# A change to a kernel

A Trainium2 kernel in raw Bass. Each change is traced through the code before it is run; then its result is given, and at the end why.

## The inputs

From the reference program:

~~~python
D_MODEL = 1024
BATCH = 1
SEQ = 512
DEPTH = 1
CHUNK = 64
Q_BLOCK = 128
MIX_WIDTH = D_MODEL
POOL_WIDTH = MIX_WIDTH // 2
POOL_WINDOWS = (2, 4, 8, 16)
POOL_GROUPS = len(POOL_WINDOWS)
POOL_GROUP_DIM = POOL_WIDTH // POOL_GROUPS
ATTN_WIDTH = MIX_WIDTH - POOL_WIDTH
DIFF_HEAD_DIM = 64
V_HEAD_DIM = 2 * DIFF_HEAD_DIM
N_DIFF_HEADS = ATTN_WIDTH // V_HEAD_DIM
IN_WIDTH = POOL_WIDTH + 3 * ATTN_WIDTH
D_FF = 2816
CONV_WIDTH = 3
ROPE_THETA = 10000.0
EPS = 1e-6
PLE_DIM = 256
ATT_HEADS = 8
ATT_HEAD_DIM = 64
KV_LATENT = 128
IDX_HEADS = 8
IDX_HEAD_DIM = 64
TOPK_MAX = 256
ATT_SCALE = ATT_HEAD_DIM ** -0.5
IDX_W_SCALE = (IDX_HEADS ** -0.5) * (IDX_HEAD_DIM ** -0.5)
REL_BUCKETS = 32
REL_MAX_DIST = 128
HG_HEADS = 4
HG_KEY_DIM = 128
HG_VAL_DIM = 128
ATT_WIDTH = ATT_HEADS * ATT_HEAD_DIM
IDX_Q_WIDTH = IDX_HEADS * IDX_HEAD_DIM
HG_KW = HG_HEADS * HG_KEY_DIM
HG_VW = HG_HEADS * HG_VAL_DIM
N_IN = sum(IN_SPLITS)
_drawn_inputs = setup_inputs
def setup_inputs(seed=0):
    out = dict(first_inputs(seed))
    for name, value in second_inputs(seed + 1).items():
        if name != "x":
            out[name + "_2"] = value
    return out
def setup_inputs(seed=0):
    import zlib
    import numpy as np
    out = dict(_drawn_inputs(seed))
    spreads = {}
    factors = {'lambda_k2': 6.949,
     'conv_b': 2.762,
     'rel_bias_2': 4.572,
     'kv_norm_g_2': 3.614,
     'kidx_norm_g_2': 3.128,
     'b_gate_2': 8.0,
     'ffn2_pre_g_2': 2.889,
     'ffn2_post_g_2': 4.305,
     'ple_pre_g_2': 18.262,
     'hgrn_lb_2': 3.087,
     'hgrn_norm_g_2': 4.877,
     'ple_post_g_2': 3.143}
    for name, (base, spread) in spreads.items():
        noise = np.random.default_rng([zlib.crc32(name.encode()), seed]).standard_normal(out[name].shape)
        drawn = base * np.exp(spread * noise) if base else spread * noise
        out[name] = __import__('jax').numpy.asarray(drawn.astype(out[name].dtype))
    for name, factor in factors.items():
        out[name] = (out[name] * factor).astype(out[name].dtype)
    return out
~~~

## The kernel

This version passes the check below. Parts that the changes do not touch are left out, as marked.

~~~python
from contextlib import ExitStack
import numpy as np
import concourse.bass as bass
from concourse import mybir
F32 = mybir.dt.float32
F32R = mybir.dt.float32r
BF16 = mybir.dt.bfloat16
I32 = mybir.dt.int32
ALU = mybir.AluOpType
ACT = mybir.ActivationFunctionType
AX_X = mybir.AxisListType.X
P = 128
T = 512
D = 1024
DC = D // P
FF = 2816
FC = FF // P
QB = T // P
EPS = 1e-6
HEADS = 4
# ... lines 21 to 26 left out
WINDOWS = (2, 4, 8, 16)
# ... lines 28 to 34 left out
BANKS = 4
DOWN_ORDER = [2 * j + half for half in range(2) for j in range(4)]
AUX_BANKS = 3
# ... lines 38 to 52 left out
TILES1 = [(kind, h) for h in range(HEADS) for kind in "qkv"] + [("p", g) for g in range(len(WINDOWS))]
LEAD1 = 3
LEAD2 = TILES2.index("gate0") + 4
STAGES = (("proj1", 16, DC), ("wo", DC, DC), ("up1", 2 * FC, DC), ("down1", 2 * DC, DOWN_CHUNKS),
# ... lines 57 to 65 left out
EARLY = {UNIT[name][0] + 3 for name in ("proj1", "wo", "up1", "up2", "proj2", "branch", "out", "up3", "ple")}
EARLY |= {UNIT["ple"][0] + i for i in (1, 2)}
BLOCKS_OF = [c for _, n, c in STAGES for _i in range(n)]
def spread(first_tile, end_tile, rates):
    steps, at, end = [], first_tile * DC, end_tile * DC
    for rate in rates:
        pieces, left = [], min(rate, end - at)
        while left:
            n = min(left, DC - at % DC)
            pieces.append((at // DC, at % DC, at % DC + n))
            at, left = at + n, left - n
        steps.append(pieces)
    assert at == end, (at, end)
    return steps
# ... lines 80 to 82 left out
FILL1 = spread(LEAD1, len(TILES1), [7] * ATT_STEPS)
# ... lines 84 to 88 left out
FILL2 = spread(LEAD2, len(TILES2), _rates + [
    _left * (e + 1) // HGRN_STEPS - _left * e // HGRN_STEPS for e in range(HGRN_STEPS)])
TILE = {}
_uses = [0] * (BANKS + AUX_BANKS)
# ... lines 93 to 95 left out
def _tiles(name, first, end, over=BANKS, start=0):
    for i in range(first, end):
        _tile(name, i, start + i % over)
_tiles("proj1", 0, 16, 3)
_tiles("attn", 0, HEADS, 1, 3)
_tiles("wo", 0, DC)
_tiles("up1", 0, AUX_BANKS, AUX_BANKS, BANKS)
_tiles("up1", AUX_BANKS, 2 * FC)
_tiles("down1", 0, DC)
_tiles("up2", 0, AUX_BANKS, AUX_BANKS, BANKS)
_tiles("up2", AUX_BANKS, 2 * FC)
_tiles("down2", 0, DC)
_tiles("proj2", 0, TILES2.index("gate0"))
_tiles("proj2", TILES2.index("gate0"), len(TILES2), 2)
# ... lines 110 to 116 stand in the diff
_tiles("pproj", 0, DC)
_tiles("ple", 0, DC)
AUX = {}
def _aux(*name):
    AUX[name] = len(AUX)
# ... lines 122 to 141 left out
for _g in range(len(WINDOWS)):
# ... lines 143 to 146 left out
AFTER2[4].append(("spread", "ckv"))
AFTER2[5] += [("stat", "kidx"), ("wturn", 0)]
AFTER2[6] += [("spread", "kidx"), ("ckvtok", 0)]
# ... lines 150 to 152 left out
_room = TILES2.index("gate0") - 1 - 7
for _s in range(len(IDX_STEPS)):
    AFTER2[7 + _s // 2 * _room // (len(IDX_STEPS) // 2 - 1)].append(("idx", _s))
for _n in AFTER2:
    for _ev in AFTER2[_n]:
        if _ev[0] not in ("stat", "spread"):
# ... lines 159 to 170 left out
STAT = {n: i for i, n in enumerate(
    ["norm1"] + [f"head{h}" for h in range(4)] + ["norm2", "final1", "pre1", "post1", "mixpre", "ckv", "kidx"]
    + [f"hgrn{h}" for h in range(4)] + ["postmix", "pre2", "post2", "plepre", "plepost"])}
SUM = {n: i for i, n in enumerate(n for n in (m.replace("head0", "head").replace("hgrn0", "hgrn") for m in STAT)
                                  if n.rstrip("123") == n or n.rstrip("123") not in ("head", "hgrn"))}
# ... lines 176 to 192 left out
def constants():
    i = np.arange(P)
    ident = np.eye(P, dtype=np.float32)
# ... lines 196 to 224 left out
def two_blocks(nc, ins, spill, bias_rows, out):
    with ExitStack() as ctx:
        base = (nc.sbuf_base + 31) // 32 * 32
        arena_bytes = (nc.sbuf_usable_end - base) // 32 * 32 - 64
        ctx.enter_context(nc.sbuf_tensor("arena", [P, arena_bytes // 4], F32))
# ... lines 230 to 254 left out
        ident = keep("ident", [P, P])
        ones = keep("ones", [P, P])
        sum_sq = keep("sum_sq", [P, T])
        sq = keep("sq", [P, 2, T])
        chunk = keep("chunk", [P, 2, T])
        root = keep("root", [P, 4 * QB])
        inverse = keep("inverse", [P, 4 * QB])
        diagonal = keep("diagonal", [P, T])
        rstd = keep("rstd", [P, T])
# ... lines 264 to 303 left out
        mix_hi = placer(q1_at, q1_at + DC * T * 4)("mix_hi", [P, DC, T], F32R)
        mix_lo = placer(before_softmax, before_softmax + DC * T * 4)("mix_lo", [P, DC, T], F32R)
# ... lines 306 to 366 left out
        bank = [ctx.enter_context(nc.psum_tensor(f"bank{i}", [P, T], F32)) for i in range(8)]
        stat_bank = bank[7]
        def tile_bank(stage, i):
            return bank[TILE[stage, i][0]]
        def aux_bank(*name):
            return bank[BANKS + AUX[name] % AUX_BANKS]
        def tile_sem(stage, i):
            return bank_free[TILE[stage, i][0]]
        def tile_read(stage, i):
            return tile_sem(stage, i), TILE[stage, i][1] + 1
        def tile_done(stage, i):
# ... lines 378 to 383 stand in the diff
            return aux_sem(*name), AUX[name] // AUX_BANKS + 1
        def prm(name, i=0, rows=P):
            return par[0:rows, PARAMS[name][0] + i:PARAMS[name][0] + i + 1]
        def sem(name):
            return ctx.enter_context(nc.semaphore(name))
# ... lines 389 to 392 left out
        bank_free = [sem(f"bank_free{i}") for i in range(BANKS + AUX_BANKS)]
        aux_ready = sem("aux_ready")
        aux_free = [sem(f"aux_free{i}") for i in range(AUX_BANKS)]
        head_ready = sem("head_ready")
# ... lines 397 to 403 stand in the diff
        sum_added = sem("sum_added")
        folded_ready = sem("folded_ready")
        head_sq = sem("head_sq")
        chunk_ready = sem("chunk_ready")
# ... lines 408 to 418 left out
        dve_step = sem("dve_step")
# ... lines 420 to 461 left out
        def _(sp):
            def load_unit(src, u, slot, size):
                sp.dma_start(raw[:, slot, 0:size], src).then_inc(raw_loaded[slot], 16)
            def load_stage(name):
                first, n, blocks = UNIT[name]
                src = ins["w_" + name]
# ... lines 468 to 497 left out
            sp.dma_start(ident[:, :], ins["c_ident"]).then_inc(const_loaded, 16)
            sp.dma_start(ones[:, :], ins["c_ones"]).then_inc(const_loaded, 16)
# ... lines 500 to 506 left out
        def _(pool):
            def split_unit(u, size, it=0, per_loop=0):
                slot, half = u % SLOTS, u % SLOTS
                hi, lo, src = w_hi[:, half, 0:size], w_lo[:, half, 0:size], raw[:, slot, 0:size]
                pool.wait_ge(unit_high, u + 1 + it * per_loop)
                pool.tensor_tensor(lo, src, hi.bitcast(F32), ALU.subtract).then_inc(unit_split, 1)
# ... lines 513 to 525 left out
            def make_diff(e):
# ... lines 527 to 532 left out
                src = run[h % 2][:, max(0, l - 6), :].rearrange("p (n c) -> p n c", c=2 * b)
# ... lines 534 to 544 left out
            pool.wait_ge(rstd_ready, STAT["kidx"] + 1)
# ... lines 546 to 566 left out
        def _(pe):
            mm = nc.tensor.matmul
# ... lines 569 to 574 left out
            def unit_blocks(u, n, dst, chunk_at, hi, lo, first, last, it=0, per_loop=0, ready=None,
# ... lines 576 to 578 left out
                for c in range(n):
# ... lines 580 to 583 left out
                    mm(dst[:, :], wh, hi[:, k, :], start=(first and c == 0), stop=False)
                    mm(dst[:, :], wh, lo[:, k, :], start=False, stop=False)
                    step = mm(dst[:, :], wl, hi[:, k, :], start=False, stop=(last and c == n - 1))
# ... lines 587 to 592 left out
            def fill(stage, pieces):
                for t, c0, c1 in pieces:
# ... lines 595 to 598 left out
                    for c in range(c0, c1):
                        cols = slice(c * P, (c + 1) * P)
                        wh, wl = w_hi[:, u % SLOTS, cols], w_lo[:, u % SLOTS, cols]
                        mm(dst[:, :], wh, a_hi[:, c, :], start=(c == 0), stop=False)
                        mm(dst[:, :], wh, a_lo[:, c, :], start=False, stop=False)
                        step = mm(dst[:, :], wl, a_hi[:, c, :], start=False, stop=(c == DC - 1))
                    if c1 == DC:
                        step.then_inc(unit_done, 1)
            def aux_wait(*name):
                n = AUX[name]
                if n >= AUX_BANKS:
                    pe.wait_ge(aux_free[n % AUX_BANKS], n // AUX_BANKS)
                return bank[BANKS + n % AUX_BANKS]
            def sum_columns(source, column=0, start=True, stop=True):
                for j in range(QB):
                    step = mm(stat_bank[:, column + j:column + j + 1], source[:, j * P:(j + 1) * P], ones[:, 0:1],
                              start=start and (stop or j == 0), stop=stop and (start or j == QB - 1))
                return step
            def stat_bank_free(name):
                if STAT[name]:
                    pe.wait_ge(rstd_ready, STAT[name])
            def sum_x(name):
                stat_bank_free(name)
# ... lines 622 to 629 left out
                sum_columns(sum_sq).then_inc(total_ready, 1)
            def sum_head(group, h):
                pe.wait_ge(head_sq, h + {"head": 1, "hgrn": 7}[group])
                if h == 0:
# ... lines 634 to 642 stand in the diff
            def first_three(stage, split, hi=a_hi, lo=a_lo, spread_after=()):
                first = UNIT[stage][0]
                for i in range(3):
                    wait_bank(stage, i)
                pe.wait_ge(unit_split, first + 3)
                for k in range(DC):
                    pe.wait_ge(act_ready, SPLIT[split] + k + 1)
                    for i in range(3):
                        dst, cols = tile_bank(stage, i), slice(k * P, (k + 1) * P)
                        wh, wl = w_hi[:, (first + i) % SLOTS, cols], w_lo[:, (first + i) % SLOTS, cols]
                        mm(dst[:, :], wh, hi[:, k, :], start=(k == 0), stop=False)
                        mm(dst[:, :], wh, lo[:, k, :], start=False, stop=False)
                        step = mm(dst[:, :], wl, hi[:, k, :], start=False, stop=(k == DC - 1))
                        if k == DC - 1:
# ... lines 657 to 664 stand in the diff
                first_three(stage, split)
                if not summed:
                    sum_x(split)
                fill(stage, [(3, 0, 4)])
                spread(split)
                fill(stage, [(3, 4, DC)])
            def folded_tiles(stage):
                first_three(stage, "pre1")
                sum_x("final1")
# ... lines 674 to 686 stand in the diff
                    first_tiles(stage, split, summed)
                with pe.Fori(0, n // 4 - 1) as it:
                    for j in range(4, 8):
                        wait_bank(stage, j, it)
# ... lines 691 to 702 left out
            def aux1(t):
# ... lines 704 to 706 left out
                if name[0] == "rope":
                    mm(dst[:, :], rot[:, :], unrot[:, name[1] % 2, :], start=True, stop=True).then_inc(aux_ready, 1)
                else:
                    for j in range(QB):
                        step = pe.transpose(dst[:, j * P:(j + 1) * P], v1t[name[1] % 2][:, j * P:(j + 1) * P],
                                            ident[:, :])
                    step.then_inc(aux_ready, 1)
            first_three("proj1", "norm1")
# ... lines 715 to 717 left out
            for a in range(ATT_STEPS + 2):
                if a == 0:
                    fill("proj1", [(3, 0, 4)])
                    spread("norm1")
# ... lines 722 to 724 left out
                if a < ATT_STEPS:
# ... lines 726 to 729 left out
                    for n, dst in enumerate(scores):
                        rows = slice(64 * n, 64 * n + 64)
                        mm(dst[:, 0:end], q1[rows, h, i * P:end], k1[rows, h, 0:end], start=True, stop=False)
                    for dst in scores:
                        mm(dst[:, end - 64:end], neg_row[0:1, :], one_row[0:1, :], start=False,
# ... lines 735 to 739 left out
                if 1 <= a <= ATT_STEPS:
                    dst = aux_wait("turn", a - 1)
                    pe.wait_ge(attn_ready, a)
                    for j in range((a - 1) % QB + 1):
                        step = pe.transpose(dst[:, j * P:(j + 1) * P], attn[:, (a - 1) % 2, j * P:(j + 1) * P],
                                            ident[:, :])
                    step.then_inc(aux_ready, 1)
                if a < 2:
                    dst = aux_wait("bias", a)
                    cols = slice(0, T) if a == 0 else slice(T, BIAS_COLS)
                    mm(dst[0:DSA_HEADS, 0:cols.stop - cols.start], rel[:, :], onehot[:, cols], start=True,
                       stop=True).then_inc(aux_ready, 1)
                if a >= 2:
# ... lines 753 to 759 left out
                    for j in range(i + 1):
                        step = mm(dst[:, i * P:(i + 1) * P], v1[:, j, h, :], attn_t[:, b % 2, j * P:(j + 1) * P],
# ... lines 762 to 764 left out
                if a >= 6 and a % QB == 2:
                    sum_head("head", (a - 6) // QB)
                if a == ATT_STEPS:
                    for g in range(len(WINDOWS)):
# ... lines 769 to 775 stand in the diff
            down("down1", 0)
            hidden("up2", "pre1", AUX["pool", len(WINDOWS) - 1] + 1)
            down("down2", 1)
            total_x("post1")
            pe.wait_ge(const2_loaded, 16 * 3)
            for i in range(AUX_BANKS):
                wait(tile_read("up2", i))
            for n in range(LEAD2):
# ... lines 784 to 787 left out
                for kind, m in AFTER2[n]:
                    if kind == "stat":
                        pe.wait_ge(head_sq, 5 + (m == "kidx"))
                        stat_bank_free(m)
                        sum_columns(sq[:, int(m == "kidx"), :]).then_inc(total_ready, 1)
                    elif kind == "spread":
                        spread(m)
                    elif kind == "wturn":
                        dst = aux_wait(kind, m)
                        wait(tile_read("proj2", 2))
                        for j in range(QB):
                            step = pe.transpose(dst[:, j * 8:j * 8 + 8], widx_t[0:8, j * P:(j + 1) * P],
                                                ident[0:8, 0:8])
                        step.then_inc(aux_ready, 1)
                    elif kind == "ckvtok":
                        dst = aux_wait(kind, m)
                        pe.wait_ge(norm_ready, 1)
                        for j in range(QB):
                            step = pe.transpose(dst[:, j * P:(j + 1) * P], ckv[:, j * P:(j + 1) * P], ident[:, :])
                        step.then_inc(aux_ready, 1)
                    elif kind == "qlat":
# ... lines 809 to 811 left out
                        mm(dst[:, :], wuk[rows, m // 2, :], qa[rows, (m // 2) % 2, :], start=True,
                           stop=True).then_inc(aux_ready, 1)
                    elif kind == "vturn":
                        dst = aux_wait(kind, m)
                        wait(tile_read("proj2", 11 + m))
                        for j in range(QB):
                            step = pe.transpose(dst[:, j * P:(j + 1) * P], i_t[:, m % 2, j * P:(j + 1) * P],
                                                ident[:, :])
                        step.then_inc(aux_ready, 1)
                    else:
# ... lines 822 to 826 left out
                        mm(dst[:, 0:(i + 1) * P], qidx[rows, h // 2, i * P:(i + 1) * P],
                           kidx[rows, 0:(i + 1) * P], start=True, stop=True).then_inc(aux_ready, 1)
            for a in range(DSA_STEPS + 4):
# ... lines 830 to 859 left out
                if a >= 11 and a % 8 == 3:
# ... lines 861 to 864 left out
                    for n in range(2):
                        step = mm(dst[64 * n:64 * n + 64, :], wuv[:, 2 * t + n, :], olat[:, n, :], start=True,
# ... lines 867 to 869 left out
            def hgrn_out(h):
                wait_bank("hgrn", h)
# ... lines 872 to 875 left out
                dst = tile_bank("hgrn", h)
                for i in range(QB):
# ... lines 878 to 882 left out
                    for n, (j, pairs) in enumerate(blocks):
                        step = mm(dst[:, i * P:(i + 1) * P], v2[:, j, h, :], pairs, start=(n == 0),
                                  stop=(n == len(blocks) - 1))
                step.then_inc(head_ready, 1)
            for h in range(HEADS):
# ... lines 888 to 890 left out
                for j in range(QB):
                    cols = slice(j * P, (j + 1) * P)
                    step = mm(dst[:, cols], hk[:, s, cols], hq[:, s, cols], start=True, stop=True)
                step.then_inc(aux_ready, 1)
                for l, b in enumerate(LEVELS):
# ... lines 896 to 904 left out
                    for j, q0, n, col in pieces:
                        step = mm(dst[:, col:col + n], qk[:, e % 2, j * P:(j + 1) * P], qk[:, e % 2, q0:q0 + n],
# ... lines 907 to 911 left out
                    if h and l == 8:
                        sum_head("hgrn", h - 1)
            hgrn_out(HEADS - 1)
            for i, units in [(0, 1), (2, 0), (1, 1), (3, 2)] + [(i, 1) for i in range(4, 2 * DC)]:
                first = UNIT["branch"][0]
                wait_bank("branch", i)
                chunks = 4 * (i % 2)
                unit_blocks(first + i, 4, tile_bank("branch", i), chunks, a_hi, a_lo, True, True,
# ... lines 920 to 925 stand in the diff
            for i in range(3, DC):
                project("out", i, None, h_hi, h_lo)
            total_x("postmix")
            hidden("up3", "pre2", len(AUX))
            down("down3", 2)
            for i in range(DC):
# ... lines 932 to 934 left out
                if i == 4:
                    spread("post2")
# ... lines 937 to 940 left out
                for c in range(2):
                    cols = slice((2 * (i % 4) + c) * P, (2 * (i % 4) + c + 1) * P)
                    wh, wl = w_hi[:, u % SLOTS, cols], w_lo[:, u % SLOTS, cols]
                    mm(dst[:, :], wh, p_split[:, c, :], start=(c == 0), stop=False)
                    mm(dst[:, :], wh, p_split[:, 2 + c, :], start=False, stop=False)
                    step = mm(dst[:, :], wl, p_split[:, c, :], start=False, stop=(c == 1))
# ... lines 947 to 952 left out
        def _(act):
# ... lines 954 to 966 left out
            def tile_finished(stage, i):
# ... lines 968 to 971 left out
                group = first + 8 * (i // 4)
                if i % 4 == 0:
                    for n in range(4):
                        units_done(group + n + 1)
                units_done(group + 5 + i % 4)
# ... lines 977 to 980 left out
            def square(stage, k, src, made, scale=1.0):
                q = square_at(stage, k)
                wait(made)
                if q >= 2:
                    act.wait_ge(sum_added, q - 1)
                fn(sq[:, q % 2, :], src, ACT.Square, scale=scale).then_inc(sq_ready, 1)
            def take_root(name, width, columns=QB):
                act.wait_ge(total_ready, SUM[name] + 1)
                fn(root[:, 0:columns], stat_bank[:, 0:columns], ACT.Sqrt, bias=prm("eps"), scale=1.0 / width).then_inc(
# ... lines 990 to 992 left out
            def square_head(group, h, src):
                if h >= 2:
                    act.wait_ge(head_summed, h - 1 + (3 if group == "hgrn" else 0))
                fn(sq[:, h % 2, :], src[:, h, :], ACT.Square).then_inc(head_sq, 1)
            def high(c, dst):
                act.wait_ge(chunk_ready, c + 1)
                fn(dst, chunk[:, c % 2, :], ACT.Copy).then_inc(hi_ready, 1)
# ... lines 1000 to 1022 left out
            for dst, name in ((rot[:, :], "c_rot"), (pool_w[:, :, :], "pool_w"), (count[:, :, :], "c_count"),
                              (onehot[:, :], "c_onehot"), (rel[:, :], "rel")):
                src = ins[name].rearrange("p (g c) -> p g c", g=4) if name == "c_count" else ins[name]
                act.dma_start(dst, src).then_inc(const1_loaded, 16)
# ... lines 1027 to 1054 left out
            def keep_values(h):
                act.wait_ge(aux_ready, AUX["vtok", h] + 1)
# ... lines 1057 to 1062 left out
            for a in range(ATT_STEPS + 2):
# ... lines 1064 to 1081 left out
                if 1 <= a <= ATT_STEPS:
                    act.wait_ge(aux_ready, AUX["turn", a - 1] + 1)
# ... lines 1084 to 1086 left out
                if a < 2:
                    act.wait_ge(aux_ready, AUX["bias", a] + 1)
# ... lines 1089 to 1110 left out
            for k in range(DC):
                if k == DC - 1:
                    last_tile_finished("wo")
                else:
                    tile_finished("wo", k)
                wait(tile_read("wo", k))
# ... lines 1117 to 1142 left out
                square("final1", k, x[:, k, :], tile_read("down1", k))
                square("pre1", k, x[:, k, :], tile_read("down1", k), prm("norm_final_g", k))
            unit_high_part(UNIT["up2"][0] + 3)
            act.wait_ge(total_ready, SUM["pre1"] + 1)
            take_root("final1", D)
            act.wait_ge(folded_ready, 1)
            fn(root[:, 0:QB], folded, ACT.Sqrt, bias=prm("eps"), scale=1.0 / D).then_inc(root_ready, 1)
            for n in range(2):
                units_done(UNIT["up2"][0] + n + 1)
            def silus(stage, turn):
                first = UNIT[stage][0]
                slots = [gate, silu]
                def one(i, it=0, per_loop=0):
                    if i > 1:
                        units_done(first + 2 * i + 1, it, 2 * per_loop)
                    act.wait_ge(tile_sem(stage, 2 * i), TILE[stage, 2 * i][1] + 1 + it * (2 * per_loop // BANKS))
# ... lines 1159 to 1176 left out
            def load_bias(h):
                src = bias_rows[h]
# ... lines 1179 to 1194 left out
            for n, name in enumerate(TILES2[:LEAD2]):
# ... lines 1196 to 1204 left out
                elif kind in SPILLED:
# ... lines 1206 to 1209 left out
                    act.wait_ge(spill_made, 1 + [m for m in TILES2 if m[:2] in SPILLED].index(name))
                    act.dma_start(spill[s], spill_slot[s % 2][:, :]).then_inc(spill_out[s % 2], 16)
                for ev, m in AFTER2[n]:
# ... lines 1213 to 1218 left out
                    act.wait_ge(aux_ready, AUX[ev, m] + 1)
# ... lines 1220 to 1241 left out
            for a in range(DSA_STEPS + 4):
                if 2 <= a < DSA_STEPS + 2:
                    b = a - 2
                    act.wait_ge(aux_ready, AUX["turn2", b] + 1)
# ... lines 1246 to 1263 left out
                if 3 <= a < DSA_STEPS + 3 and (a - 3) % QB == QB - 1:
                    h = (a - 3) // QB
                    act.wait_ge(head_ready, HEADS + h + 1)
                    if h >= 2:
                        act.wait_ge(aux_ready, AUX["ya", (h - 2) // 2] + 1)
# ... lines 1269 to 1282 left out
            act.wait_ge(aux_ready, AUX["ya", 3] + 1)
            for h in range(HEADS):
                act.dma_start(hg[:, h, :], spill[4 + h]).then_inc(hg_loaded, 16)
            def keep_head(h):
                act.wait_ge(head_ready, HEADS + DSA_HEADS + h + 1)
                fn(oh[:, h, :], tile_bank("hgrn", h)[:, :], ACT.Copy).then_inc(tile_sem("hgrn", h), 1)
                wait(tile_read("hgrn", h))
                square_head("hgrn", h, oh)
            def keep_far_pairs(h, m):
                if h >= 2:
                    act.wait_ge(head_ready, HEADS + DSA_HEADS + h - 1)
                act.wait_ge(aux_ready, AUX["pair", h, m] + 1)
                src = aux_bank("pair", h, m)
# ... lines 1296 to 1341 left out
            act.wait_ge(aux_ready, len(AUX))
# ... lines 1343 to 1345 left out
            for t in range(4):
                act.wait_ge(chunk_ready, SPLIT["y"] + t + 1)
# ... lines 1348 to 1413 left out
        def _(dve):
            v = nc.vector
            steps = [0]
            def step(ins_, it=0, per_loop=0):
                steps[0] += 1
                ins_.then_inc(dve_step, 1)
                dve.wait_ge(dve_step, steps[0] + (it * per_loop if per_loop else 0))
            def wait(pair):
                dve.wait_ge(pair[0], pair[1])
            def invert(name, columns=QB):
# ... lines 1424 to 1435 stand in the diff
                v.tensor_copy(dst[:, :], stat_bank[:, :]).then_inc(rstd_ready, 1)
# ... lines 1437 to 1460 stand in the diff
                v.tensor_tensor(dst, chunk[:, c % 2, :], hi.bitcast(F32), ALU.subtract).then_inc(act_ready, 1)
            def made(c):
                dve.wait_ge(chunk_ready, c + 1)
            def slot_free(c):
                if c >= 2:
                    dve.wait_ge(act_ready, c - 1)
# ... lines 1467 to 1472 left out
                dve.wait_ge(hi_ready, SPLIT[stage] + k + 1)
                v.scalar_tensor_tensor(a_lo[:, k, :], x[:, k, :], prm(g, k), a_hi[:, k, :].bitcast(F32), ALU.mult,
                                       ALU.subtract).then_inc(act_ready, 1)
            def scaled_done(stage, units):
# ... lines 1477 to 1483 stand in the diff
            def norm_to_split(name, stage, g):
                rsqrt(name)
                c0 = SPLIT[stage]
                for k in range(DC + 1):
                    if k < DC:
                        slot_free(c0 + k)
                        v.scalar_tensor_tensor(chunk[:, (c0 + k) % 2, :], x[:, k, :], prm(g, k), rstd[:, :],
                                               ALU.mult, ALU.mult).then_inc(chunk_ready, 1)
                    if k:
                        made(c0 + k - 1)
# ... lines 1494 to 1521 left out
            def add_tiles(stage, square_stage, split=None, folded_to=None):
                for k in range(DC):
# ... lines 1524 to 1534 left out
                            act_ready, 1)
                    add_square(square_stage, k)
                    if folded_to:
                        add_square(folded_to, k)
# ... lines 1539 to 1545 stand in the diff
                        if last_read is not None:
                            wait(last_read(k))
                        if k >= 2:
                            dve.wait_ge(signal, before + k - 1)
                        factor = rstd if k else stat_bank
                        step(v.scalar_tensor_tensor(chunk[:, k % 2, :], src[:, k, :], prm(g, k), factor[:, :],
                                                    ALU.mult, ALU.mult))
                        v.tensor_tensor(x[:, k, :], x[:, k, :], chunk[:, k % 2, :], ALU.add).then_inc(signal, 1)
                    if k == 0:
                        take_rstd(name)
# ... lines 1556 to 1571 left out
            dve.sem_inc(chunk_ready, DC)
# ... lines 1573 to 1595 left out
            v.tensor_tensor(cos[:, :], cos[:, :], rstd[:, :], ALU.mult).then_inc(cos_scaled, 1)
            v.tensor_tensor(sin[:, :], sin[:, :], rstd[:, :], ALU.mult).then_inc(cos_scaled, 1)
            dve.wait_ge(cos_scaled, 2)
            def take_tile1(t):
# ... lines 1600 to 1603 left out
                if kind == "v":
                    if h >= 2:
                        dve.wait_ge(aux_ready, AUX["vtok", h - 2] + 1)
# ... lines 1607 to 1609 left out
                v.tensor_tensor(dst, tile_bank("proj1", t)[:, :], rstd[:, :], ALU.mult).then_inc(
                    tile_sem("proj1", t), 1)
            def rotate(t):
# ... lines 1613 to 1617 left out
                dve.wait_ge(aux_ready, AUX["rope", r] + 1)
# ... lines 1619 to 1625 left out
            def pool_difference(t):
# ... lines 1627 to 1630 left out
                src, shift, n = pool_in[:, g % 2, :], 1, 0
                while shift < w:
                    to = pool_s[:, n % 2, :]
                    step(v.tensor_tensor(to[:, PAD:], src[:, PAD:], src[:, PAD - shift:PAD + T - shift], ALU.add))
                    src, shift, n = to, 2 * shift, n + 1
# ... lines 1636 to 1646 left out
            for a in range(ATT_STEPS + 1):
                if a < ATT_STEPS:
                    end = (a % QB + 1) * P
                    for n in range(2):
                        s = 2 * (a % 2) + n
                        dve.wait_ge(aux_ready, AUX["score", a, n] + 1)
# ... lines 1653 to 1656 left out
                if a:
# ... lines 1658 to 1661 left out
                    if b >= 2:
                        dve.wait_ge(aux_ready, AUX["turn", b - 2] + 1)
# ... lines 1664 to 1681 left out
            for g in range(4):
                c = SPLIT["mix1"] + g
                dve.wait_ge(aux_ready, AUX["pool", g] + 1)
                slot_free(c)
                step(v.tensor_scalar(chunk[:, c % 2, :], aux_bank("pool", g)[:, :], prm("pool_scale", g), None,
                                     ALU.mult))
                dve.sem_inc(aux_sem("pool", g), 1)
                dve.sem_inc(chunk_ready, 1)
                low(c, mix_lo[:, g, :], mix_hi[:, g, :])
            norm_heads("head", o1, lambda h: prm("attn_norm_g", h), SPLIT["mix1"] + 4, mix_hi, mix_lo)
            dve.wait_ge(unit_split, UNIT["wo"][0] + SLOTS)
            add_tiles("wo", "norm2", ("norm2", "norm_ffn_g"))
# ... lines 1694 to 1700 left out
            def conv_pairs(turn, it=0, skip=0):
# ... lines 1702 to 1704 left out
                for j in range(2):
                    for n, dst in ((0, gate), (1, val)):
# ... lines 1707 to 1709 left out
                        v.tensor_tensor(b[:, :], tile_bank("up1", tile)[:, :], rstd[:, :], ALU.mult).then_inc(
# ... lines 1711 to 1722 left out
                        if n == 0:
                            dve.sem_inc(gate_ready, 1)
# ... lines 1725 to 1738 left out
            conv_pairs(FC // 2 - 1)
            add_tiles("down1", "final1", folded_to="pre1")
            dve.sem_inc(chunk_ready, DC)
            split_unit(UNIT["up2"][0] + 3)
# ... lines 1743 to 1757 stand in the diff
                v.scalar_tensor_tensor(x[:, k, :], x[:, k, :], prm("norm_final_g", k), rstd_mix[:, :], ALU.mult,
                                       ALU.mult).then_inc(x_ready, 1)
            def hiddens(stage, turn):
                first = UNIT[stage][0]
                slots = [gate, silu]
                def pairs(at, it=0, skip=0, finish=()):
                    u0 = first + 4 * at
                    for j in range(2):
# ... lines 1766 to 1768 left out
                        v.tensor_tensor(slots[j][:, :], bank[g][:, :], rstd[:, :], ALU.mult).then_inc(bank_free[g], 1)
# ... lines 1770 to 1772 left out
                        v.tensor_tensor(val[:, :], bank[u][:, :], rstd[:, :], ALU.mult).then_inc(bank_free[u], 1)
# ... lines 1774 to 1807 left out
            hiddens("up2", 1)
            branch_kept("down2", "post1")
            add_branch("post1", "ffn1_post_g", y, lambda k: tile_read("down2", k), x_ready, DC,
                       split=("mixpre", "mix_pre_g"))
# ... lines 1812 to 1818 stand in the diff
                kind, t = name.rstrip("0123456789"), int(name[len(name.rstrip("0123456789")):] or 0)
                wait(tile_done("proj2", n))
                if kind in SPILLED:
                    s = SPILLED[kind] + t
# ... lines 1823 to 1825 left out
                elif kind == "qa":
                    if t >= 2:
                        dve.wait_ge(aux_ready, AUX["qlat", 2 * t - 3] + 1)
                    dst = qa[:, t % 2, :]
                elif kind == "i":
                    if t >= 2:
                        dve.wait_ge(aux_ready, AUX["vturn", t - 2] + 1)
# ... lines 1833 to 1838 left out
            def norm_keys(name):
                n, src, dst, g = {"ckv": (0, ckv_raw, ckv, "kv_norm_g"),
# ... lines 1841 to 1843 left out
                v.scalar_tensor_tensor(dst[:, :], src[:, :], prm(g), rstd[:, :], ALU.mult, ALU.mult).then_inc(
# ... lines 1845 to 1872 left out
            for n in range(TILES2.index("gate0")):
                take_tile2(n)
                for ev, m in AFTER2[n]:
                    if ev == "spread":
                        norm_keys(m)
                    elif ev == "wturn":
                        dve.wait_ge(aux_ready, AUX["wturn", 0] + 1)
# ... lines 1880 to 1908 left out
            for a in range(DSA_STEPS + 4):
                if a < DSA_STEPS:
# ... lines 1911 to 1913 left out
                    dve.wait_ge(aux_ready, AUX["logit", a] + 1)
# ... lines 1915 to 1927 left out
                if 1 <= a <= DSA_STEPS:
                    b = a - 1
                    end, s = (b % QB + 1) * P, b % 2
                    if b >= 2:
                        dve.wait_ge(aux_ready, AUX["turn2", b - 2] + 1)
# ... lines 1933 to 1945 left out
                if a >= 11 and a % 8 == 3:
                    t = (a - 11) // 8
                    dve.wait_ge(aux_ready, AUX["ya", t] + 1)
                    step(v.tensor_copy(ya[:, t, :], aux_bank("ya", t)[:, :]))
                    dve.sem_inc(aux_sem("ya", t), 1)
                    dve.sem_inc(chunk_ready, 1)
            def make_qk(e):
# ... lines 1953 to 1956 left out
                if e >= 2:
                    dve.wait_ge(aux_ready, AUX["pair", (e - 2) // 9, (e - 2) % 9] + 1)
# ... lines 1959 to 1962 left out
            def keep_pairs(name, h, level):
                dve.wait_ge(aux_ready, AUX[name] + 1)
# ... lines 1965 to 2016 left out
            for m in range(DC):
# ... lines 2018 to 2028 left out
                v.tensor_tensor(chunk[:, c % 2, :], gated[:, 0, :], gated[:, 1, :], ALU.add).then_inc(
# ... lines 2030 to 2040 left out
            for c in range(2):
# ... lines 2042 to 2044 left out
                v.tensor_copy(chunk[:, n % 2, :], pe_in[:, c, :]).then_inc(chunk_ready, 1)
# ... lines 2046 to 2052 left out
            for k in range(DC + 1):
                if k < DC:
# ... lines 2055 to 2057 left out
                    v.tensor_tensor(slots[k % 2][:, :], tile_bank("ple", k)[:, :], rstd[:, :], ALU.mult).then_inc(
# ... lines 2059 to 2068 left out
def _units(w, blocks, columns=None):
# ... lines 2070 to 2141 left out
def kernel(**inputs):
# ... lines 2143 to 2146 left out
    ins = {name: nc.dram_tensor(f"in_{name}", a.shape, mybir.dt.from_np(a.dtype), kind="ExternalInput").ap()
           for name, a in arrays.items()}
    spill = nc.dram_tensor("spill", (28, P, T), F32, kind="Internal").ap()
    bias_rows = nc.dram_tensor("bias_rows", (DSA_HEADS, P, BIAS_COLS), F32, kind="Internal").ap()
# ... lines 2151 to 2154 left out
~~~

## The check

Each version is built for the chip and then run in the instruction-level simulator with its race detector on. The run must end, and the outputs must be finite and agree with the reference within bounds. A version can fail by a data race, a semaphore race, a deadlock, NaN or inf, wrong values, a read of memory that it has not written, or a refusal by the build. The simulator fills memory that was never written with NaN and refuses most reads of bytes that still belong to an earlier tile.

## Change 1, to the kernel above

~~~diff
--- before.py
+++ after.py
@@ -110,7 +110,8 @@
 _tiles("olat", 0, DSA_HEADS, 2, 2)
 _tiles("hgrn", 0, HEADS, 2, 2)
 _tiles("branch", 0, 2 * DC)
-_tiles("out", 0, DC)
+_tiles("out", 0, AUX_BANKS, AUX_BANKS, BANKS)
+_tiles("out", AUX_BANKS, DC)
 _tiles("up3", 0, AUX_BANKS, AUX_BANKS, BANKS)
 _tiles("up3", AUX_BANKS, 2 * FC)
 _tiles("down3", 0, DC)
@@ -378,6 +379,11 @@
             if stage.startswith("down"):
                 return unit_done, UNIT[stage][0] + 8 * (i // 4) + 5 + i % 4
             return unit_done, UNIT[stage][0] + i + 1
+        def norm_of(name):
+            group, h = name[:-1], name[-1]
+            if group in ("head", "hgrn"):
+                return group, QB * int(h), bank[BANKS + int(h)]
+            return name, QB * (name == "pre1"), stat_bank
         def aux_sem(*name):
             return aux_free[AUX[name] % AUX_BANKS]
         def aux_read(*name):
@@ -397,7 +403,7 @@
         total_ready = sem("total_ready")
         root_ready = sem("root_ready")
         head_summed = sem("head_summed")
-        diagonal_ready = sem("diagonal_ready")
+        inverse_ready = sem("inverse_ready")
         spread_ready = sem("spread_ready")
         rstd_ready = sem("rstd_ready")
         sq_ready = sem("sq_ready")
@@ -634,9 +640,17 @@
                     stat_bank_free(group + "0")
                 sum_columns(sq[:, h % 2, :], QB * h).then_inc(total_ready if h == HEADS - 1 else head_summed, 1)
             def spread(name):
-                pe.wait_ge(diagonal_ready, STAT[name] + 1)
-                stat_bank_free(name)
-                mm(stat_bank[:, :], ones[:, :], diagonal[:, :], start=True, stop=True).then_inc(spread_ready, 1)
+                group, column, dst = norm_of(name)
+                pe.wait_ge(inverse_ready, SUM[group] + 1)
+                if group == name:
+                    stat_bank_free(name)
+                for j in range(QB):
+                    step = mm(dst[:, j * P:(j + 1) * P], inverse[:, column + j:column + j + 1].broadcast_to([P, P]),
+                              ident[:, :], start=True, stop=True)
+                step.then_inc(spread_ready, 1)
+            def aux_all_free(n):
+                for b in range(AUX_BANKS):
+                    pe.wait_ge(aux_free[b], (n - b + AUX_BANKS - 1) // AUX_BANKS)
             def total_x(name):
                 sum_x(name)
                 spread(name)
@@ -657,8 +671,10 @@
                             step.then_inc(unit_done, 1)
                     if spread_after and k == 0:
                         sum_head("head", HEADS - 1)
-                    if k in spread_after:
-                        spread(f"head{spread_after.index(k)}")
+                        aux_all_free(AUX["pool", len(WINDOWS) - 1] + 1)
+                    for h in range(HEADS):
+                        if spread_after and spread_after[h] == k:
+                            spread(f"head{h}")
             def first_tiles(stage, split, summed=False):
                 if summed:
                     sum_x(split)
@@ -674,13 +690,13 @@
                 pe.wait_ge(sum_added, square_at("pre1", DC - 1) + 1)
                 sum_columns(sums["pre1"], QB).then_inc(total_ready, 1)
                 fill(stage, [(3, 0, 3)])
+                pe.wait_ge(folded_ready, 1)
                 spread("final1")
                 fill(stage, [(3, 3, DC)])
                 spread("pre1")
             def hidden(stage, split, aux_before, summed=False):
                 first, n, blocks = UNIT[stage]
-                for b in range(AUX_BANKS):
-                    pe.wait_ge(aux_free[b], (aux_before - b + AUX_BANKS - 1) // AUX_BANKS)
+                aux_all_free(aux_before)
                 if split == "pre1":
                     folded_tiles(stage)
                 else:
@@ -769,7 +785,7 @@
                         dst = aux_wait("pool", g)
                         pe.wait_ge(pool_ready, g + 1)
                         mm(dst[:, :], pool_w[:, g, :], pool_d[:, g, :], start=True, stop=True).then_inc(aux_ready, 1)
-            first_three("wo", "mix1", mix_hi, mix_lo, spread_after=(1, 2, 3, 4))
+            first_three("wo", "mix1", mix_hi, mix_lo, spread_after=(1, 2, 2, 3))
             for i in range(3, DC):
                 project("wo", i, None, mix_hi, mix_lo)
             hidden("up1", "norm2", AUX["pool", len(WINDOWS) - 1] + 1)
@@ -920,6 +936,7 @@
                             ready=(act_ready, SPLIT["y"] + chunks) if i < 2 else None, units=units)
                 if i == 0:
                     sum_head("hgrn", HEADS - 1)
+                    aux_all_free(len(AUX))
                 for h in range(HEADS) if i == 2 else ():
                     spread(f"hgrn{h}")
             first_three("out", "merged", h_hi, h_lo)
@@ -1424,12 +1441,7 @@
                 dve.wait_ge(root_ready, SUM[name] + 1)
                 if name in LAST_ON_PE:
                     dve.sem_inc(sum_added, 1)
-                step(v.reciprocal(inverse[:, 0:columns], root[:, 0:columns]))
-            def make_diagonal(column=0):
-                v.tensor_tensor(diagonal[:, :].rearrange("p (j t) -> p j t", j=QB),
-                                ident[:, :].rearrange("p (o t) -> p o t", o=1).broadcast_to([P, QB, P]),
-                                inverse[:, column:column + QB].rearrange("p (j o) -> p j o", o=1).broadcast_to(
-                                    [P, QB, P]), ALU.mult).then_inc(diagonal_ready, 1)
+                v.reciprocal(inverse[:, 0:columns], root[:, 0:columns]).then_inc(inverse_ready, 1)
             def take_rstd(name, dst=rstd):
                 n = STAT[name]
                 dve.wait_ge(spread_ready, n + 1)
@@ -1437,24 +1449,20 @@
                 dve.wait_ge(rstd_ready, n + 1)
             def norm_heads(group, src, g, before, hi, lo):
                 invert(group, HEADS * QB)
-                make_diagonal()
                 for h in range(HEADS):
                     c = before + h
-                    take_rstd(f"{group}{h}")
-                    if h + 1 < HEADS:
-                        make_diagonal(QB * (h + 1))
+                    name = f"{group}{h}"
+                    dve.wait_ge(spread_ready, STAT[name] + 1)
+                    slot_free(c)
+                    v.scalar_tensor_tensor(chunk[:, c % 2, :], src[:, h, :], g(h), norm_of(name)[2][:, :], ALU.mult,
+                                           ALU.mult).then_inc(chunk_ready, 1)
+                    made(c)
+                    dve.sem_inc(rstd_ready, 1)
                     if h:
                         low(c - 1, lo[:, 3 + h, :], hi[:, 3 + h, :])
-                    slot_free(c)
-                    if h:
-                        dve.wait_ge(chunk_ready, c)
-                    v.scalar_tensor_tensor(chunk[:, c % 2, :], src[:, h, :], g(h), rstd[:, :], ALU.mult,
-                                           ALU.mult).then_inc(chunk_ready, 1)
-                    made(c)
                 low(before + HEADS - 1, lo[:, 3 + HEADS, :], hi[:, 3 + HEADS, :])
             def rsqrt(name):
                 invert(name)
-                make_diagonal()
                 take_rstd(name)
             def low(c, dst, hi):
                 dve.wait_ge(hi_ready, c + 1)
@@ -1477,7 +1485,6 @@
                 dve.sem_inc(chunk_ready, DC)
                 split_unit(UNIT[units][0] + 3)
                 invert(stage)
-                make_diagonal()
                 if units.startswith("up"):
                     split_unit(UNIT[units][0] + 4)
                 take_rstd(stage)
@@ -1539,7 +1546,6 @@
                     late_splits(stage, k)
             def add_branch(name, g, src, last_read, signal, before, square_stage=None, split=None, units={}):
                 invert(name)
-                make_diagonal()
                 dve.wait_ge(spread_ready, STAT[name] + 1)
                 for k in range(DC + 1):
                     if k < DC:
@@ -1743,15 +1749,15 @@
             invert("final1")
             pre_sum = stat_bank[:, QB:2 * QB]
             dve.wait_ge(total_ready, SUM["pre1"] + 1)
+            dve.wait_ge(inverse_ready, SUM["final1"] + 1)
             step(v.tensor_tensor(folded, pre_sum, inverse[:, 0:QB], ALU.mult))
             v.tensor_tensor(folded, folded, inverse[:, 0:QB], ALU.mult).then_inc(folded_ready, 1)
             dve.wait_ge(folded_ready, 1)
-            make_diagonal()
             take_rstd("final1", rstd_mix)
             dve.wait_ge(root_ready, SUM["pre1"] + 1)
             step(v.reciprocal(inverse[:, QB:2 * QB], root[:, 0:QB]))
-            step(v.tensor_tensor(inverse[:, QB:2 * QB], inverse[:, QB:2 * QB], inverse[:, 0:QB], ALU.mult))
-            make_diagonal(QB)
+            v.tensor_tensor(inverse[:, QB:2 * QB], inverse[:, QB:2 * QB], inverse[:, 0:QB], ALU.mult).then_inc(
+                inverse_ready, 1)
             split_unit(UNIT["up2"][0] + 4)
             take_rstd("pre1")
             def finish_norm(k):
@@ -1812,7 +1818,6 @@
             dve.sem_inc(chunk_ready, DC)
             split_unit(UNIT["proj2"][0] + 3)
             invert("mixpre")
-            make_diagonal()
             take_rstd("mixpre", rstd_mix)
             def take_tile2(n):
                 name = TILES2[n]
~~~

### Trace

1. The hunks, in order.
- `_tiles("out", ...)`: tiles 0-2 move to banks 4-6; tiles 3-7 take banks 3,0,1,2,3.
- `norm_of`: head or hgrn h gives columns 4h and bank 4+h; other names give `stat_bank`, with column 4 for pre1.
- `diagonal_ready` becomes `inverse_ready`.
- `spread`: four matmuls, stationary `inverse` column broadcast, moving `ident`. `aux_all_free` is added.
- `first_three`: an aux wait at k=0, spreads at (1,2,2,3).
- `folded_tiles`: PE waits `folded_ready`. `hidden` calls the helper.
- Branch: `aux_all_free(len(AUX))` at i=0.
- `invert`: the reciprocal increments `inverse_ready`; `make_diagonal` is gone with its calls.
- `norm_heads`: reads the spread from PSUM directly and uses `sem_inc(rstd_ready)`.
- final1/pre1: one wait is added, and the last product increments `inverse_ready`.

2. Arithmetic of `spread`. The Trainium skill's TensorE page gives lhsT.T @ rhs. With lhsT[k,m] = inverse[k,c+j] and rhs = I, out[m,n] = inverse[n,c+j]. The old ones times diag(inverse) gave the same. The four outputs fill columns 0-127 up to 384-511. Each has start=True, which clears bits and not data, and nothing accumulates later, so the earlier quarters stay. Both operands come from `keep` with the default dtype, [P,P] against [P,128], in SBUF. The broadcast only makes an in-partition step of 0; dim 0 still steps one row. The Trainium skill does not forbid that for a stationary operand.

3. Is `ident` loaded when PE first reads it, at norm1? `ident` and `ones` both add 16 to `const_loaded`. A PE wait that covers `ones` cannot tell the two apart without covering both; the wait itself is left out. DVE also read `ident` here before. No printed line opens a gap.

4. Counts of `inverse_ready`. SUM order: norm1 0, head 1, norm2 2, final1 3, pre1 4, post1 5, mixpre 6, ckv 7, kidx 8, hgrn 9. Each `invert` adds one; pre1 has no `invert`, but its last tensor_tensor adds one. spread("head0") to "head3" all wait 2, spread("final1") waits 4, spread("pre1") waits 5, spread("hgrn3") waits 10. These match. `norm_of("final1")` has group "final" and falls through; `int(h)` is evaluated only for head or hgrn.

5. Can DVE rewrite `inverse` while PE reads it? The next `invert` waits `root_ready`, which follows ACT's `total_ready` wait, which follows a PE sum issued after the previous spread. MATMULs complete in program order. For ckv/kidx, spread ckv is at AFTER2[4] and stat kidx at AFTER2[5]. For pre1, DVE writes columns 4:8 only after `take_rstd("final1", rstd_mix)` has waited for the spread that reads 0:4, and the bytes are disjoint. Columns 4:8 were last read at spread("head1"), far earlier. This closes.

6. Same-engine visibility, now that `step` is gone from the reciprocal. In the folded code `inverse[:, 0:QB]` is read by DVE, and `dve.wait_ge(inverse_ready, SUM["final1"] + 1)` stands before it. The pre1 reciprocal keeps its `step`, and the product follows. Elsewhere DVE does not read `inverse` in the printed lines. `root`: ACT's next write follows PE's next sum, or `folded_ready` for pre1, both behind the reciprocal's completion.

7. `pre_sum` lies in bank 7, columns 4:8. Could spread("final1") overwrite it before DVE has read it? `inverse_ready` alone would allow that. `pe.wait_ge(folded_ready, 1)` stands directly before the spread, and the second product increments it after the `step` on the first, so the read is complete.

8. Head spreads into banks 4, 5, 6, 7 at wo. Are the aux tiles consumed? After k=0, `sum_head("head", 3)` then `aux_all_free(AUX["pool",3]+1)`. With N = the count, bank b needs (N-b+2)//3, the number of aux indices congruent to b below N. DVE raises it after `step` has waited for the pool read. Bank 7: head3 is spread only after `inverse_ready` 2, hence after ACT read all 16 sum columns; all four head sums precede that.

9. Does this wait deadlock? Pool tile 3 needs `slot_free` and ACT's high parts. If ACT puts `take_root("head")` first, its `total_ready` was already raised by the sum before the wait. DVE then reaches `invert("head", 16)` with no further PE help.

10. Spread positions. PE at k=4 needs act_ready mix1+5, the low of head0. DVE emits that after head1's product, which needs head1's spread. PE: k=1 head0, k=2 heads 1 and 2, k=3 head3. All four are issued before k=4, and k=7 needs only the final `low`. No cycle.

11. `norm_heads` slots. h=0, c=before: `slot_free` asks act_ready >= c-1, so low(c-2) is done. h=1: asks `before`, meaning low(before-1), issued earlier. h=3: asks before+2, low(before+1), emitted at h=2. The chunk half is therefore free each time. The product has one PSUM input beside SBUF `src`, which the VectorE rule permits. `made(c)` waits for completion before `sem_inc(rstd_ready,1)`, so the count rises only after the PSUM read; after head3 it is 5 = STAT["norm2"], what `sum_x("norm2")` awaits.

12. Who next writes banks 4-6? `aux_all_free` in up1 does not cover DVE's head reads. But up1's first matmul waits act_ready SPLIT["norm2"]+1, raised by DVE after every `made(c)` in `norm_heads`. Ordered. For hgrn, the next writer is out tile 0 in bank 4, waiting act_ready SPLIT["merged"]+1. The merge follows branch tile 1, which multiplies the hgrn chunks normalised by those reads. The merge lines are partly left out, but the dependency is by data.

13. hgrn entry. At i=0 sum_head 3, then all aux freed; at i=2 the four spreads; i=1 comes afterward and needs chunks 4-7. The pair readers precede this stage and need nothing later from PE, since `hgrn_out(3)` already used their results. up2's tiles 0-2 were awaited by `tile_read("up2", i)`.

14. "out" bookkeeping. `_tile` counts uses per bank: bank 4 gets its out use between up2 and up3, so wait_bank("up3",0) covers it. Tile 3 on bank 3 follows branch 15. Printed readers go through `tile_bank`/`tile_read`; the loops of up3 take their base from TILE. The exact out reader is left out.

15. Weighing. Nothing printed opens a race or a cycle. The riskiest new access is DVE reading the head spreads straight from banks 4-7; it is closed by `made(c)` before `sem_inc(rstd_ready, 1)` and by the act_ready waits of the next tiles. The stationary operand with step 0 leaves a small build risk. A pass is expected.

Verdict before the run: it passes the check (chance of passing: 86 in 100).

### Result

The version passed the check.

## Why change 1 passed

A near version failed with a data race:

~~~text
PsumBankConflict: PSUM bank conflict (core 0): PE WRITE(bank7) and the earlier DVE READ(bank7) both use PSUM bank 7, partitions 0-31, and nothing orders them: the earlier instruction is DVE instruction #613 and engine PE is only synchronized with DVE instructions through #612.
Prior Instruction I-9814 : DVE TensorTensor wait:S[inverse_ready]>=4 out=[dt.float32@small_71_set+56:[[64, 128], [1, 4]]] in=[dt.float32@bank7_set+4:[[512, 128], [1, 4]], dt.float32@inverse_64_set:[[16, 128], [1, 4]]] op=AluOpType.mult  update:S[dve_step]++1
[cut]
~~~

From that version to this one:

~~~diff
--- before.py
+++ after.py
@@ -691,4 +691,5 @@
                 sum_columns(sums["pre1"], QB).then_inc(total_ready, 1)
                 fill(stage, [(3, 0, 3)])
+                pe.wait_ge(folded_ready, 1)
                 spread("final1")
                 fill(stage, [(3, 3, DC)])
~~~

The easiest break is bank 7 around `final1`. `pre_sum = stat_bank[:, QB:2 * QB]` is still to be read by DVE when `spread("final1")` overwrites the whole bank. Previously `spread` waited on `diagonal_ready`, raised by a `make_diagonal()` that stood after both folded products, so the read was covered. The change removes that block, and `inverse_ready` now rises at the reciprocal in `invert("final1")`, before the read. `stat_bank_free` counts only earlier norms through `rstd_ready`.

`pe.wait_ge(folded_ready, 1)` restores the order: the second product increments `folded_ready`, and `step(...)` has already waited for the first product, which reads `pre_sum`.

The near version lacks only that line. Its message names DVE #613, waiting `S[inverse_ready]>=4`, reading `bank7_set+4`, while PE is synchronized only through #612, likely the reciprocal. The 4 is `SUM["final1"] + 1`. The rule applied is the message's: two engines on one PSUM bank and partitions need an order. The Trainium skill's PSUM page agrees, stating that such an overlap raises `PSUM_COLLISION` on the chip; neither version was run there (not run).

The head spreads read directly from banks 4 to 7 are held by `made(c)` before `dve.sem_inc(rstd_ready, 1)` and by the next tiles' `act_ready` waits.

The trace in hindsight. The forecast was right. Step 7 decided it: it asked whether `spread("final1")` could overwrite `pre_sum`, noted that `inverse_ready` alone would allow it, and closed it with the `folded_ready` wait, exactly the line the near version lacks. Recounted: `SUM["final1"]` is 3, so the wait is 4, as the message prints; `STAT["norm2"]` is 5.

Step 2 took the dtype from the left-out `keep`, step 3 left the PE's constant wait open, and steps 12 to 14 leaned on left-out merge, `hgrn_out` and `wait_bank` lines. The pass settles the build doubt about the step-0 stationary operand and, for the simulator, these orders.

To carry over. When a semaphore is moved to an earlier producer instruction, list every read that stood between the old and new increments, and check that the waiter cannot overwrite what they read, counting whole PSUM banks.
